# A change to a kernel

A Trainium2 kernel in Tile. Each change is traced through the code before it is run; then its result is given, and at the end why.

## The inputs

From the reference program:

~~~python
D_MODEL = 2048
BATCH = 1
SEQ = 512
DEPTH = 1
N_MIXERS = 2
GRID_W = 64
N_HEADS = 16
HEAD_DIM = D_MODEL // N_HEADS
WIN_H_MAX = 8
WIN_W = 16
CONV_WIDTH = 31
D_FF = 4 * D_MODEL
N_CONV_LAYERS = (DEPTH + N_MIXERS - 1) // N_MIXERS
N_NA_LAYERS = DEPTH // N_MIXERS
NORM_EPS = 1e-5
kernel_name = "hybrid_conformer_natten_encoder"
_drawn_inputs = setup_inputs
def setup_inputs(seed: int = 0) -> dict:
    key = jax.random.key(seed)
    ks = jax.random.split(key, 24)
    def nrm(k, shape, scale):
        return jax.random.normal(k, shape, jnp.float32) * scale
    d = D_MODEL
    return {
        "x": nrm(ks[0], (BATCH, SEQ, d), 1.0),
        "norm_mix_g": 1.0 + nrm(ks[1], (DEPTH, d), 0.02),
        "norm_ffn_g": 1.0 + nrm(ks[2], (DEPTH, d), 0.02),
        "final_norm_g": 1.0 + nrm(ks[3], (d,), 0.02),
        "conv_w_pw1": nrm(ks[4], (N_CONV_LAYERS, d, 2 * d), d ** -0.5),
        "conv_b_pw1": nrm(ks[5], (N_CONV_LAYERS, 2 * d), 0.02),
        "conv_w_dw": nrm(ks[6], (N_CONV_LAYERS, CONV_WIDTH, d), CONV_WIDTH ** -0.5),
        "conv_b_dw": nrm(ks[7], (N_CONV_LAYERS, d), 0.02),
        "conv_ln_g": 1.0 + nrm(ks[8], (N_CONV_LAYERS, d), 0.02),
        "conv_ln_b": nrm(ks[9], (N_CONV_LAYERS, d), 0.02),
        "conv_w_pw2": nrm(ks[10], (N_CONV_LAYERS, d, d), d ** -0.5),
        "conv_b_pw2": nrm(ks[11], (N_CONV_LAYERS, d), 0.02),
        "na_w_qkv": nrm(ks[12], (N_NA_LAYERS, d, 3 * d), d ** -0.5),
        "na_b_qkv": nrm(ks[13], (N_NA_LAYERS, 3 * d), 0.02),
        "na_rpb": nrm(ks[14], (N_NA_LAYERS, N_HEADS, 2 * WIN_H_MAX - 1, 2 * WIN_W - 1), 0.1),
        "na_w_o": nrm(ks[15], (N_NA_LAYERS, d, d), d ** -0.5),
        "na_b_o": nrm(ks[16], (N_NA_LAYERS, d), 0.02),
        "ffn_w_up": nrm(ks[17], (DEPTH, d, D_FF), d ** -0.5),
        "ffn_w_down": nrm(ks[18], (DEPTH, D_FF, d), D_FF ** -0.5),
    }
def setup_inputs(seed=0):
    import zlib
    import numpy as np
    out = dict(_drawn_inputs(seed))
    spreads = {}
    factors = {'norm_mix_g': 4.394,
     'norm_ffn_g': 3.32,
     'final_norm_g': 8.683,
     'conv_b_pw1': 4.394,
     'conv_ln_g': 4.199,
     'conv_ln_b': 4.88,
     'conv_b_pw2': 3.203,
     'conv_b_dw': 7.13}
    for name, (base, spread) in spreads.items():
        noise = np.random.default_rng([zlib.crc32(name.encode()), seed]).standard_normal(out[name].shape)
        drawn = base * np.exp(spread * noise) if base else spread * noise
        out[name] = __import__('jax').numpy.asarray(drawn.astype(out[name].dtype))
    for name, factor in factors.items():
        out[name] = (out[name] * factor).astype(out[name].dtype)
    return out
~~~

## The kernel

This version passes the check below.

~~~python
from contextlib import ExitStack
import concourse.bass as bass
import concourse.tile as tile
from concourse import mybir
from concourse.masks import make_identity
from concourse._compat import with_exitstack
F32 = mybir.dt.float32
F32R = mybir.dt.float32r
AF = mybir.ActivationFunctionType
ALU = mybir.AluOpType
PSUM = bass.MemoryType.PSUM
P = 128
T = 512
D = 2048
DFF = 8192
NK = D // P
CW = 31
HALF = CW // 2
UW = T + CW - 1
EPS = 1e-5
C_GMIX, C_GFFN, C_GFIN, C_BA, C_BG, C_BDW, C_LNG, C_LNB, C_BPW2 = (16 * i for i in range(9))
POOL_TAPS = 5
LAST_POOL, LAST_PE = 6, 11
FF_CHUNK = 1024
@with_exitstack
def conformer_layer(ctx: ExitStack, tc: tile.TileContext, xT, vecs, wdw, w1, w2, wup, wdn, outT):
    nc = tc.nc
    const = ctx.enter_context(tc.tile_pool(name="const", bufs=1))
    acts = ctx.enter_context(tc.tile_pool(name="acts", bufs=1))
    wpool = ctx.enter_context(tc.tile_pool(name="wpool", bufs=4))
    pp = ctx.enter_context(tc.tile_pool(name="pp", bufs=4, space=PSUM))
    vec = const.tile([P, 144], F32, name="vec")
    nc.scalar.dma_start(out=vec, in_=vecs)
    wd = const.tile([P, NK, CW], F32, name="wd")
    nc.scalar.dma_start(out=wd, in_=wdw)
    ident = const.tile([P, P], F32, name="ident")
    make_identity(nc, ident)
    ones = const.tile([P, P], F32, name="ones")
    nc.vector.memset(ones, 1.0)
    nmean = const.tile([P, P], F32, name="nmean")
    nc.vector.memset(nmean, -1.0 / P)
    mhalf = const.tile([P, 4], F32, name="mhalf")
    nc.vector.memset(mhalf, -0.5)
    def col(base, k):
        return vec[:, base + k : base + k + 1]
    pieces = []
    w1v = w1.rearrange("(k p) (s c) -> p s k c", p=P, s=2)
    for j in range(NK):
        for k in range(0, NK, 4):
            pieces.append((w1v[:, :, k : k + 4, j * P : (j + 1) * P], [P, 2, 4, P]))
    n_p1 = len(pieces)
    def wide(w, r0, c0):
        pieces.append((w[r0 : r0 + 2 * P, c0 : c0 + 512].rearrange("(k p) c -> p k c", p=P), [P, 2, 512]))
    for g in range(4):
        for k in range(0, NK, 2):
            wide(w2, k * P, g * 512)
    for c in range(DFF // FF_CHUNK):
        for g in range(FF_CHUNK // 512):
            for k in range(0, NK, 2):
                wide(wup, k * P, c * FF_CHUNK + g * 512)
        for g in range(4):
            for k in range(0, FF_CHUNK // P, 2):
                wide(wdn, c * FF_CHUNK + k * P, g * 512)
    raws, prepped = {}, {}
    state = {"raw": 0, "prep": 0}
    def fetch(upto):
        while state["raw"] < min(upto, len(pieces)):
            i = state["raw"]
            src, shape = pieces[i]
            r = wpool.tile(shape, F32, tag="wr", name=f"wr{i}")
            if len(shape) == 4:
                for s in range(2):
                    nc.sync.dma_start(out=r[:, s], in_=src[:, s])
            else:
                nc.sync.dma_start(out=r, in_=src)
            raws[i] = r
            state["raw"] += 1
    def prep(upto):
        fetch(upto + 2)
        while state["prep"] < min(upto, len(pieces)):
            i = state["prep"]
            shape = pieces[i][1]
            r = raws.pop(i)
            hi = wpool.tile(shape, F32R, tag="wh", name=f"wh{i}")
            lo = wpool.tile(shape, F32R, tag="wl", name=f"wl{i}")
            nc.scalar.copy(out=hi, in_=r)
            eng = nc.gpsimd if i < n_p1 else nc.vector
            eng.tensor_tensor(out=lo, in0=r, in1=hi.bitcast(F32), op=ALU.subtract)
            prepped[i] = (hi, lo)
            state["prep"] += 1
    def mm3(out, wh, wl, xh, xl, start, stop):
        nc.tensor.matmul(out, lhsT=wh, rhs=xh, start=start, stop=False)
        nc.tensor.matmul(out, lhsT=wh, rhs=xl, start=False, stop=False)
        nc.tensor.matmul(out, lhsT=wl, rhs=xh, start=False, stop=stop)
    def bank(tag, name):
        return pp.tile([P, T], F32, tag=tag, name=name)
    def spread(r, name, pool):
        dg = pool.tile([P, 4, P], F32, tag="diag", name=f"dg_{name}", bufs=1)
        nc.vector.tensor_tensor(
            out=dg,
            in0=ident[:, None, :].to_broadcast([P, 4, P]),
            in1=r[:, :, None].to_broadcast([P, 4, P]),
            op=ALU.mult,
        )
        b = bank("x", f"sp_{name}")
        nc.tensor.matmul(b, lhsT=ones, rhs=dg.rearrange("p a b -> p (a b)"), start=True, stop=True)
        return b
    def colsum(b, c0, parts):
        for t in range(4):
            for n, s in enumerate(parts):
                nc.tensor.matmul(
                    b[:, c0 + t : c0 + t + 1],
                    lhsT=s[:, t * P : (t + 1) * P],
                    rhs=ones[:, 0:1],
                    start=n == 0,
                    stop=n == len(parts) - 1,
                )
    def rms_scale(parts, name, pool):
        b = bank("x", f"cs_{name}")
        colsum(b, 0, parts)
        ms = pool.tile([P, 4], F32, tag="ms", name=f"ms_{name}", bufs=2)
        nc.vector.tensor_scalar(out=ms, in0=b[:, 0:4], scalar1=1.0 / D, scalar2=EPS, op0=ALU.mult, op1=ALU.add)
        r = pool.tile([P, 4], F32, tag="rr", name=f"rr_{name}", bufs=2)
        nc.gpsimd.tensor_tensor(out=r, in0=ms, in1=mhalf, op=ALU.pow)
        return spread(r, name, pool)
    p1 = ExitStack()
    ph1 = p1.enter_context(tc.tile_pool(name="ph1", bufs=2, reuse_waits="tile"))
    xg = [ph1.tile([P, 4, T], F32, tag=f"v{g}", name=f"x{g}", bufs=1) for g in range(4)]
    for g in range(4):
        nc.sync.dma_start(out=xg[g], in_=xT[g * 4 * P : (g + 1) * 4 * P].rearrange("(k p) t -> p k t", p=P))
        fetch(g + 1)
    ubuf = [ph1.tile([P, UW], F32, tag=f"u{i}", name=f"u{i}", bufs=1) for i in range(3)]
    for u in ubuf:
        nc.gpsimd.memset(u[:, 0:HALF], 0.0)
        nc.gpsimd.memset(u[:, HALF + T : UW], 0.0)
    def split_scaled(pool, tag, name, src, g):
        hi = pool.tile([P, T], F32R, tag=tag[0], name=f"{name}h", bufs=1)
        lo = pool.tile([P, T], F32R, tag=tag[1], name=f"{name}l", bufs=1)
        nc.scalar.activation(out=hi, in_=src, func=AF.Copy, scale=g)
        nc.vector.scalar_tensor_tensor(
            out=lo, in0=src, scalar=g, in1=hi.bitcast(F32), op0=ALU.mult, op1=ALU.subtract
        )
        return hi, lo
    ah, al = [], []
    for k in range(NK):
        if k % 4 == 0:
            prep(k // 4 + 1)
        hi, lo = split_scaled(acts, (f"a{2 * k}", f"a{2 * k + 1}"), f"hn{k}", xg[k // 4][:, k % 4, :], col(C_GMIX, k))
        ah.append(hi)
        al.append(lo)
    def pw1(j):
        pa, pg = bank("mm", f"pa{j}"), bank("mm", f"pg{j}")
        for k in range(0, NK, 4):
            i = 4 * j + k // 4
            prep(i + 4)
            wh, wl = prepped.pop(i)
            for kk in range(4):
                for s, b in ((0, pa), (1, pg)):
                    mm3(b, wh[:, s, kk], wl[:, s, kk], ah[k + kk], al[k + kk], k + kk == 0, k + kk == NK - 1)
        return pa, pg
    first = pw1(0)
    ss = None
    for k in range(NK):
        sq = ph1.tile([P, T], F32, tag="sq", name=f"sqx{k}")
        nc.scalar.activation(out=sq, in_=xg[k // 4][:, k % 4, :], func=AF.Square)
        if ss is None:
            ss = ph1.tile([P, T], F32, tag="S", name="ssx", bufs=1)
            nc.vector.tensor_copy(out=ss, in_=sq)
        else:
            nc.vector.tensor_add(out=ss, in0=ss, in1=sq)
    rbank = rms_scale([ss], "mix", ph1)
    rmix = ph1.tile([P, T], F32, name="rmix", bufs=1)
    nc.scalar.copy(out=rmix, in_=rbank)
    vg = [None] * 4
    nkt = None
    S = Q = None
    vlast = sqlast = None
    for j in range(NK):
        pa, pg = first if j == 0 else pw1(j)
        if j == NK - 3:
            dgw = ph1.tile([P, LAST_PE, P], F32, name="dgw", bufs=1)
            for n in range(LAST_PE):
                c = LAST_POOL + n
                nc.scalar.activation(out=dgw[:, n], in_=ident, func=AF.Copy, scale=wd[:, NK - 1, c : c + 1])
        tg = ph1.tile([P, T], F32, tag="tg", name=f"tg{j}", bufs=1)
        nc.vector.tensor_mul(out=tg, in0=pg, in1=rmix)
        nc.scalar.activation(out=tg, in_=tg, func=AF.Sigmoid, bias=col(C_BG, j))
        ta = ph1.tile([P, T], F32, tag="ta", name=f"ta{j}", bufs=1)
        nc.vector.tensor_mul(out=ta, in0=pa, in1=rmix)
        u = ubuf[j % 3]
        nc.vector.scalar_tensor_tensor(
            out=u[:, HALF : HALF + T], in0=ta, scalar=col(C_BA, j), in1=tg, op0=ALU.add, op1=ALU.mult
        )
        last = j == NK - 1
        npool = LAST_POOL if last else POOL_TAPS
        npe = LAST_PE if last else 0
        pc = nkt if j > 1 else None
        for n in range(npool):
            pm = ph1.tile([P, T], F32, tag="pm", name=f"pm{j}_{n}", bufs=3)
            if n == 0:
                nc.scalar.activation(
                    out=pm, in_=u[:, 0:T], func=AF.Identity, scale=wd[:, j, 0:1], bias=col(C_BDW, j)
                )
            else:
                nc.scalar.activation(out=pm, in_=u[:, n : n + T], func=AF.Copy, scale=wd[:, j, n : n + 1])
            if pc is None:
                pc = pm
            else:
                pn = ph1.tile([P, T], F32, tag="pc", name=f"pc{j}_{n}")
                nc.gpsimd.tensor_add(out=pn, in0=pc, in1=pm)
                pc = pn
        if npe:
            acce = bank("mm", "acce")
            for n in range(npe):
                c = npool + n
                nc.tensor.matmul(acce, lhsT=dgw[:, n], rhs=u[:, c : c + T], start=n == 0, stop=n == npe - 1)
        vt = ph1.tile([P, T], F32, tag="vt", name=f"vt{j}")
        chain = [bank("x", f"acc{j}a"), bank("x", f"acc{j}b")]
        n0 = npool + npe
        for n in range(n0, CW):
            acc = chain[(n - n0) % 2]
            if n < n0 + 2:
                nc.vector.tensor_scalar_mul(out=acc, in0=u[:, n : n + T], scalar1=wd[:, j, n : n + 1])
            else:
                nc.vector.scalar_tensor_tensor(
                    out=acc if n < CW - 1 else vt,
                    in0=u[:, n : n + T],
                    scalar=wd[:, j, n : n + 1],
                    in1=acc,
                    op0=ALU.mult,
                    op1=ALU.add,
                )
        other = chain[(CW - n0) % 2]
        nc.vector.tensor_add(out=vt, in0=vt, in1=other)
        if npe:
            nc.vector.tensor_add(out=vt, in0=vt, in1=acce)
        if j % 4 == 0:
            vg[j // 4] = ph1.tile([P, 4, T], F32, tag=f"v{j // 4}", name=f"v{j // 4}", bufs=1)
        v = vg[j // 4][:, j % 4, :]
        if last:
            nc.vector.tensor_add(out=v, in0=vt, in1=pc)
        else:
            nc.gpsimd.tensor_add(out=v, in0=vt, in1=pc)
        if j == 0:
            kb = bank("x", "kb")
            nc.tensor.matmul(kb, lhsT=nmean, rhs=v, start=True, stop=True)
            nkt = ph1.tile([P, T], F32, name="nkt", bufs=1)
            nc.scalar.copy(out=nkt, in_=kb)
        if j <= 1:
            nc.gpsimd.tensor_add(out=v, in0=v, in1=nkt)
        sq = ph1.tile([P, T], F32, tag="sq", name=f"sq{j}")
        nc.scalar.activation(out=sq, in_=v, func=AF.Square)
        if j == 0:
            S = ph1.tile([P, T], F32, tag="S", name="S", bufs=1)
            Q = ph1.tile([P, T], F32, tag="Q", name="Q", bufs=1)
            nc.gpsimd.tensor_copy(out=S, in_=v)
            nc.gpsimd.tensor_copy(out=Q, in_=sq)
        elif j < NK - 1:
            nc.gpsimd.tensor_add(out=S, in0=S, in1=v)
            nc.gpsimd.tensor_add(out=Q, in0=Q, in1=sq)
        else:
            vlast, sqlast = v, sq
    cb = bank("x", "lnsum")
    colsum(cb, 0, [S, vlast])
    colsum(cb, 4, [Q, sqlast])
    mean = ph1.tile([P, 4], F32, name="mean", bufs=1)
    nc.vector.tensor_scalar_mul(out=mean, in0=cb[:, 0:4], scalar1=1.0 / D)
    m2 = ph1.tile([P, 4], F32, name="m2", bufs=1)
    nc.vector.tensor_mul(out=m2, in0=mean, in1=mean)
    var = ph1.tile([P, 4], F32, name="var", bufs=1)
    nc.vector.scalar_tensor_tensor(out=var, in0=cb[:, 4:8], scalar=1.0 / D, in1=m2, op0=ALU.mult, op1=ALU.subtract)
    nc.vector.tensor_scalar(out=var, in0=var, scalar1=0.0, scalar2=EPS, op0=ALU.max, op1=ALU.add)
    lnr = ph1.tile([P, 4], F32, name="lnr", bufs=1)
    nc.gpsimd.tensor_tensor(out=lnr, in0=var, in1=mhalf, op=ALU.pow)
    lnm = ph1.tile([P, 4], F32, name="lnm", bufs=1)
    nc.vector.scalar_tensor_tensor(out=lnm, in0=mean, scalar=-1.0, in1=lnr, op0=ALU.mult, op1=ALU.mult)
    ra = spread(lnr, "lnr", ph1)
    rb = spread(lnm, "lnm", ph1)
    sh, sl = [], []
    for k in range(NK):
        v = vg[k // 4][:, k % 4, :]
        t = ph1.tile([P, T], F32, tag="pc", name=f"lt{k}")
        nc.vector.tensor_mul(out=t, in0=v, in1=ra)
        nc.vector.tensor_add(out=t, in0=t, in1=rb)
        s = ph1.tile([P, T], F32, tag="pm", name=f"ls{k}", bufs=3)
        nc.scalar.activation(out=s, in_=t, func=AF.Silu, scale=col(C_LNG, k), bias=col(C_LNB, k))
        hi = acts.tile([P, T], F32R, tag=f"a{2 * k}", name=f"sh{k}")
        lo = acts.tile([P, T], F32R, tag=f"a{2 * k + 1}", name=f"sl{k}")
        nc.scalar.copy(out=hi, in_=s)
        nc.vector.tensor_sub(out=lo, in0=s, in1=hi.bitcast(F32))
        sh.append(hi)
        sl.append(lo)
    p1.close()
    ph2 = ctx.enter_context(tc.tile_pool(name="ph2", bufs=2, reuse_waits="tile"))
    ng = {"n": 0}
    pi = {"i": n_p1}
    def group(nk, rows_hi, rows_lo):
        tag = "mm" if ng["n"] % 2 == 0 else "x"
        n = ng["n"]
        ng["n"] += 1
        banks = [bank(tag, f"g{n}_{m}") for m in range(4)]
        for k2 in range(0, nk, 2):
            i = pi["i"]
            pi["i"] += 1
            prep(i + 3)
            wh, wl = prepped.pop(i)
            for kk in range(2):
                k = k2 + kk
                for m in range(4):
                    c = slice(m * P, (m + 1) * P)
                    mm3(banks[m], wh[:, kk, c], wl[:, kk, c], rows_hi[k], rows_lo[k], k == 0, k == nk - 1)
        return banks
    hT = [ph2.tile([P, 4, T], F32, tag=f"h{g}", name=f"h{g}", bufs=1) for g in range(4)]
    for g in range(4):
        nc.sync.dma_start(out=hT[g], in_=xT[g * 4 * P : (g + 1) * 4 * P].rearrange("(k p) t -> p k t", p=P))
    gh, gl = [], []
    Q2 = ph2.tile([P, T], F32, tag="Q2", name="Q2", bufs=1)
    for g in range(4):
        banks = group(NK, sh, sl)
        for m in range(4):
            k = 4 * g + m
            h = hT[g][:, m, :]
            nc.vector.scalar_tensor_tensor(
                out=h, in0=banks[m], scalar=col(C_BPW2, k), in1=h, op0=ALU.add, op1=ALU.add
            )
            if g < 3:
                hi, lo = split_scaled(ph2, (f"b{2 * k}", f"b{2 * k + 1}"), f"g{k}", h, col(C_GFFN, k))
            else:
                hi, lo = split_scaled(acts, (f"a{16 + 2 * m}", f"a{17 + 2 * m}"), f"g{k}", h, col(C_GFFN, k))
            gh.append(hi)
            gl.append(lo)
            sq = ph2.tile([P, T], F32, tag="sq", name=f"sqh{k}")
            nc.scalar.activation(out=sq, in_=h, func=AF.Square)
            if k == 0:
                nc.gpsimd.tensor_copy(out=Q2, in_=sq)
            else:
                nc.gpsimd.tensor_add(out=Q2, in0=Q2, in1=sq)
    r2 = const.tile([P, T], F32, name="r2")
    n_chunks = DFF // FF_CHUNK
    kc = FF_CHUNK // P
    Q3 = ph2.tile([P, T], F32, tag="Q2", name="Q3", bufs=1)
    q3parts = [Q3]
    for c in range(n_chunks):
        zh, zl = [], []
        for g in range(kc // 4):
            banks = group(NK, gh, gl)
            if c == 0 and g == 0:
                rb2 = rms_scale([Q2], "ffn", ph2)
                nc.scalar.copy(out=r2, in_=rb2)
            for m in range(4):
                k = 4 * g + m
                t = acts.tile([P, T], F32, tag=f"a{24 + k % 3}", name=f"zt{c}_{k}")
                nc.vector.scalar_tensor_tensor(
                    out=t, in0=banks[m], scalar=0.0, in1=r2, op0=ALU.max, op1=ALU.mult
                )
                z = acts.tile([P, T], F32, tag=f"a{27 + k % 3}", name=f"z{c}_{k}")
                nc.scalar.activation(out=z, in_=t, func=AF.Square)
                hi = acts.tile([P, T], F32R, tag=f"a{2 * k}", name=f"zh{c}_{k}")
                lo = acts.tile([P, T], F32R, tag=f"a{2 * k + 1}", name=f"zl{c}_{k}")
                nc.scalar.copy(out=hi, in_=z)
                nc.vector.tensor_sub(out=lo, in0=z, in1=hi.bitcast(F32))
                zh.append(hi)
                zl.append(lo)
        for g in range(4):
            banks = group(kc, zh, zl)
            for m in range(4):
                k = 4 * g + m
                h = hT[g][:, m, :]
                nc.vector.tensor_add(out=h, in0=h, in1=banks[m])
                if c == n_chunks - 1:
                    sq = ph2.tile([P, T], F32, tag="sq", name=f"sqo{k}")
                    nc.scalar.activation(out=sq, in_=h, func=AF.Square)
                    if k == 0:
                        nc.vector.tensor_copy(out=Q3, in_=sq)
                    else:
                        nc.vector.tensor_add(out=Q3, in0=Q3, in1=sq)
    rf = rms_scale([Q3], "fin", ph2)
    for k in range(NK):
        h = hT[k // 4][:, k % 4, :]
        o = ph2.tile([P, T], F32, tag=f"b{k}", name=f"o{k}", bufs=1)
        nc.vector.scalar_tensor_tensor(out=o, in0=h, scalar=col(C_GFIN, k), in1=rf, op0=ALU.mult, op1=ALU.mult)
        nc.sync.dma_start(out=outT[k * P : (k + 1) * P], in_=o)
def kernel(**inputs):
    import numpy as np
    import concourse.bacc as bacc
    from concourse.bass_utils import run_bass_kernel_spmd
    a = {k: np.asarray(v) for k, v in inputs.items()}
    def cols(v):
        return v.reshape(-1, P).T
    arrays = {
        "xT": np.ascontiguousarray(a["x"][0].T),
        "vecs": np.ascontiguousarray(
            np.concatenate(
                [
                    cols(a["norm_mix_g"][0]),
                    cols(a["norm_ffn_g"][0]),
                    cols(a["final_norm_g"]),
                    cols(a["conv_b_pw1"][0]),
                    cols(a["conv_b_dw"][0]),
                    cols(a["conv_ln_g"][0]),
                    cols(a["conv_ln_b"][0]),
                    cols(a["conv_b_pw2"][0]),
                ],
                axis=1,
            )
        ),
        "wdw": np.ascontiguousarray(a["conv_w_dw"][0].reshape(CW, NK, P).transpose(2, 1, 0)),
        "w1": np.ascontiguousarray(a["conv_w_pw1"][0]),
        "w2": np.ascontiguousarray(a["conv_w_pw2"][0]),
        "wup": np.ascontiguousarray(a["ffn_w_up"][0]),
        "wdn": np.ascontiguousarray(a["ffn_w_down"][0]),
    }
    nc = bacc.Bacc("TRN2", target_bir_lowering=False, num_devices=1)
    args = [
        nc.dram_tensor(n, v.shape, mybir.dt.from_np(v.dtype), kind="ExternalInput").ap() for n, v in arrays.items()
    ]
    out = nc.dram_tensor("outT", (D, T), F32, kind="ExternalOutput").ap()
    with tile.TileContext(nc) as tc:
        conformer_layer(tc, *args, out)
    r = run_bass_kernel_spmd(nc, [arrays], core_ids=[0])
    return np.ascontiguousarray(r.results[0]["outT"].T)[None]
~~~

## The check

Each version is built for the chip and then run in the instruction-level simulator with its race detector on. The run must end, and the outputs must be finite and agree with the reference within bounds. A version can fail by a data race, a semaphore race, a deadlock, NaN or inf, wrong values, a read of memory that it has not written, or a refusal by the build. The simulator fills memory that was never written with NaN and refuses most reads of bytes that still belong to an earlier tile. Tile gives a tile its slot at its first write; tiles of one tag take their slots in the order in which the code first writes them, while other ready work may be reordered; a deadlock over slots is found when the kernel is built. The race detector takes semaphore waits and drains, with what follows from them, as order. Queue order serves between TensorE's matmuls and transposes, except in the row-tile case below; on another engine it does not order a compute instruction's write after an earlier compute instruction's read, whatever the distance. It also counts as data races, when nothing orders them, two engines on one PSUM bank and 32-partition quadrant, reads included; two matmuls from different row tiles of one tiling mode into one bank and quadrant; and two Pool instructions in which different Q7 cores both read or both write the same 16 partitions, the cores being counted from each operand's start partition. A wait on an engine's compute instruction covers its earlier compute instructions. Most reads of SBUF or PSUM bytes last written under another tensor's name are refused, padding included.

## Change 1, to the kernel above

~~~diff
--- before.py
+++ after.py
@@ -21,6 +21,9 @@
 C_GMIX, C_GFFN, C_GFIN, C_BA, C_BG, C_BDW, C_LNG, C_LNB, C_BPW2 = (16 * i for i in range(9))
 POOL_TAPS = 5
 LAST_POOL, LAST_PE = 6, 11
+PRO_PIECES = 8
+SHIFT_FROM = 4
+WARM = 30
 FF_CHUNK = 1024
 @with_exitstack
 def conformer_layer(ctx: ExitStack, tc: tile.TileContext, xT, vecs, wdw, w1, w2, wup, wdn, outT):
@@ -84,7 +87,7 @@
             hi = wpool.tile(shape, F32R, tag="wh", name=f"wh{i}")
             lo = wpool.tile(shape, F32R, tag="wl", name=f"wl{i}")
             nc.scalar.copy(out=hi, in_=r)
-            eng = nc.gpsimd if i < n_p1 else nc.vector
+            eng = nc.gpsimd if PRO_PIECES <= i < n_p1 + 6 else nc.vector
             eng.tensor_tensor(out=lo, in0=r, in1=hi.bitcast(F32), op=ALU.subtract)
             prepped[i] = (hi, lo)
             state["prep"] += 1
@@ -95,7 +98,7 @@
     def bank(tag, name):
         return pp.tile([P, T], F32, tag=tag, name=name)
     def spread(r, name, pool):
-        dg = pool.tile([P, 4, P], F32, tag="diag", name=f"dg_{name}", bufs=1)
+        dg = pool.tile([P, 4, P], F32, tag="diag", name=f"dg_{name}", bufs=2 if pool is ph1 else 1)
         nc.vector.tensor_tensor(
             out=dg,
             in0=ident[:, None, :].to_broadcast([P, 4, P]),
@@ -125,10 +128,18 @@
         return spread(r, name, pool)
     p1 = ExitStack()
     ph1 = p1.enter_context(tc.tile_pool(name="ph1", bufs=2, reuse_waits="tile"))
+    warm = bank("x", "warm")
+    for _ in range(WARM):
+        nc.tensor.matmul(warm[:, 0:P], lhsT=ones, rhs=ones, start=True, stop=True)
     xg = [ph1.tile([P, 4, T], F32, tag=f"v{g}", name=f"x{g}", bufs=1) for g in range(4)]
-    for g in range(4):
-        nc.sync.dma_start(out=xg[g], in_=xT[g * 4 * P : (g + 1) * 4 * P].rearrange("(k p) t -> p k t", p=P))
-        fetch(g + 1)
+    fetch(1)
+    for k0, n in ((0, 1), (1, 1), (2, 2), (4, 2), (6, 2), (8, 4), (12, 4)):
+        nc.sync.dma_start(
+            out=xg[k0 // 4][:, k0 % 4 : k0 % 4 + n, :],
+            in_=xT[k0 * P : (k0 + n) * P].rearrange("(k p) t -> p k t", p=P),
+        )
+        fetch({4: 2, 8: 3}.get(k0, 0))
+    fetch(4)
     ubuf = [ph1.tile([P, UW], F32, tag=f"u{i}", name=f"u{i}", bufs=1) for i in range(3)]
     for u in ubuf:
         nc.gpsimd.memset(u[:, 0:HALF], 0.0)
@@ -152,7 +163,7 @@
         pa, pg = bank("mm", f"pa{j}"), bank("mm", f"pg{j}")
         for k in range(0, NK, 4):
             i = 4 * j + k // 4
-            prep(i + 4)
+            prep(min(i + 4, n_p1))
             wh, wl = prepped.pop(i)
             for kk in range(4):
                 for s, b in ((0, pa), (1, pg)):
@@ -162,7 +173,7 @@
     ss = None
     for k in range(NK):
         sq = ph1.tile([P, T], F32, tag="sq", name=f"sqx{k}")
-        nc.scalar.activation(out=sq, in_=xg[k // 4][:, k % 4, :], func=AF.Square)
+        nc.gpsimd.tensor_mul(out=sq, in0=xg[k // 4][:, k % 4, :], in1=xg[k // 4][:, k % 4, :])
         if ss is None:
             ss = ph1.tile([P, T], F32, tag="S", name="ssx", bufs=1)
             nc.vector.tensor_copy(out=ss, in_=sq)
@@ -172,29 +183,25 @@
     rmix = ph1.tile([P, T], F32, name="rmix", bufs=1)
     nc.scalar.copy(out=rmix, in_=rbank)
     vg = [None] * 4
-    nkt = None
-    S = Q = None
-    vlast = sqlast = None
-    for j in range(NK):
-        pa, pg = first if j == 0 else pw1(j)
-        if j == NK - 3:
-            dgw = ph1.tile([P, LAST_PE, P], F32, name="dgw", bufs=1)
-            for n in range(LAST_PE):
-                c = LAST_POOL + n
-                nc.scalar.activation(out=dgw[:, n], in_=ident, func=AF.Copy, scale=wd[:, NK - 1, c : c + 1])
+    box = {}
+    def glu(j, pa, pg):
         tg = ph1.tile([P, T], F32, tag="tg", name=f"tg{j}", bufs=1)
         nc.vector.tensor_mul(out=tg, in0=pg, in1=rmix)
         nc.scalar.activation(out=tg, in_=tg, func=AF.Sigmoid, bias=col(C_BG, j))
+        if j == NK - 1:
+            nc.scalar.activation(out=box["tiny"], in_=tg[:, 0:1], func=AF.Silu)
         ta = ph1.tile([P, T], F32, tag="ta", name=f"ta{j}", bufs=1)
         nc.vector.tensor_mul(out=ta, in0=pa, in1=rmix)
         u = ubuf[j % 3]
         nc.vector.scalar_tensor_tensor(
             out=u[:, HALF : HALF + T], in0=ta, scalar=col(C_BA, j), in1=tg, op0=ALU.add, op1=ALU.mult
         )
+    def conv(j):
+        u = ubuf[j % 3]
         last = j == NK - 1
         npool = LAST_POOL if last else POOL_TAPS
         npe = LAST_PE if last else 0
-        pc = nkt if j > 1 else None
+        pc = box["nkt"] if j >= SHIFT_FROM else None
         for n in range(npool):
             pm = ph1.tile([P, T], F32, tag="pm", name=f"pm{j}_{n}", bufs=3)
             if n == 0:
@@ -213,7 +220,7 @@
             acce = bank("mm", "acce")
             for n in range(npe):
                 c = npool + n
-                nc.tensor.matmul(acce, lhsT=dgw[:, n], rhs=u[:, c : c + T], start=n == 0, stop=n == npe - 1)
+                nc.tensor.matmul(acce, lhsT=box["dgw"][:, n], rhs=u[:, c : c + T], start=n == 0, stop=n == npe - 1)
         vt = ph1.tile([P, T], F32, tag="vt", name=f"vt{j}")
         chain = [bank("x", f"acc{j}a"), bank("x", f"acc{j}b")]
         n0 = npool + npe
@@ -230,60 +237,93 @@
                     op0=ALU.mult,
                     op1=ALU.add,
                 )
-        other = chain[(CW - n0) % 2]
-        nc.vector.tensor_add(out=vt, in0=vt, in1=other)
-        if npe:
-            nc.vector.tensor_add(out=vt, in0=vt, in1=acce)
+        nc.vector.tensor_add(out=vt, in0=vt, in1=chain[(CW - n0) % 2])
         if j % 4 == 0:
             vg[j // 4] = ph1.tile([P, 4, T], F32, tag=f"v{j // 4}", name=f"v{j // 4}", bufs=1)
         v = vg[j // 4][:, j % 4, :]
         if last:
-            nc.vector.tensor_add(out=v, in0=vt, in1=pc)
+            nc.vector.tensor_add(out=vt, in0=vt, in1=pc)
+            nc.vector.tensor_add(out=v, in0=vt, in1=acce)
         else:
             nc.gpsimd.tensor_add(out=v, in0=vt, in1=pc)
-        if j == 0:
-            kb = bank("x", "kb")
-            nc.tensor.matmul(kb, lhsT=nmean, rhs=v, start=True, stop=True)
-            nkt = ph1.tile([P, T], F32, name="nkt", bufs=1)
-            nc.scalar.copy(out=nkt, in_=kb)
-        if j <= 1:
-            nc.gpsimd.tensor_add(out=v, in0=v, in1=nkt)
+    def shift():
+        kb = bank("x", "kb")
+        nc.tensor.matmul(kb, lhsT=nmean, rhs=vg[0][:, 0, :], start=True, stop=True)
+        box["nkt"] = ph1.tile([P, T], F32, name="nkt", bufs=1)
+        nc.scalar.copy(out=box["nkt"], in_=kb)
+    def sums(j):
+        v = vg[j // 4][:, j % 4, :]
+        if j < SHIFT_FROM:
+            nc.gpsimd.tensor_add(out=v, in0=v, in1=box["nkt"])
         sq = ph1.tile([P, T], F32, tag="sq", name=f"sq{j}")
         nc.scalar.activation(out=sq, in_=v, func=AF.Square)
         if j == 0:
-            S = ph1.tile([P, T], F32, tag="S", name="S", bufs=1)
-            Q = ph1.tile([P, T], F32, tag="Q", name="Q", bufs=1)
-            nc.gpsimd.tensor_copy(out=S, in_=v)
-            nc.gpsimd.tensor_copy(out=Q, in_=sq)
+            box["S"] = ph1.tile([P, T], F32, tag="S", name="S", bufs=1)
+            box["Q"] = ph1.tile([P, T], F32, tag="Q", name="Q", bufs=1)
+            nc.gpsimd.tensor_copy(out=box["S"], in_=v)
+            nc.gpsimd.tensor_copy(out=box["Q"], in_=sq)
         elif j < NK - 1:
-            nc.gpsimd.tensor_add(out=S, in0=S, in1=v)
-            nc.gpsimd.tensor_add(out=Q, in0=Q, in1=sq)
+            nc.gpsimd.tensor_add(out=box["S"], in0=box["S"], in1=v)
+            nc.gpsimd.tensor_add(out=box["Q"], in0=box["Q"], in1=sq)
         else:
-            vlast, sqlast = v, sq
+            box["last"] = (v, sq)
+    for j in range(NK):
+        banks = first if j == 0 else pw1(j)
+        glu(j, *banks)
+        if j == 3:
+            shift()
+            for i in range(3):
+                sums(i)
+        if j >= 1:
+            conv(j - 1)
+            if j >= 4:
+                sums(j - 1)
+        if j == NK - 3:
+            box["tiny"] = ph1.tile([P, 1], F32, name="tiny", bufs=1)
+            box["dgw"] = ph1.tile([P, LAST_PE, P], F32, name="dgw", bufs=1)
+            for n in range(LAST_PE):
+                c = LAST_POOL + n
+                nc.scalar.activation(out=box["dgw"][:, n], in_=ident, func=AF.Copy, scale=wd[:, NK - 1, c : c + 1])
+    conv(NK - 1)
+    sums(NK - 1)
+    prep(n_p1 + 4)
+    (vlast, sqlast), S, Q = box["last"], box["S"], box["Q"]
     cb = bank("x", "lnsum")
-    colsum(cb, 0, [S, vlast])
-    colsum(cb, 4, [Q, sqlast])
-    mean = ph1.tile([P, 4], F32, name="mean", bufs=1)
-    nc.vector.tensor_scalar_mul(out=mean, in0=cb[:, 0:4], scalar1=1.0 / D)
+    for n, (c0, part) in enumerate(((0, S), (4, Q), (0, vlast), (4, sqlast))):
+        for t in range(4):
+            nc.tensor.matmul(
+                cb[:, c0 + t : c0 + t + 1],
+                lhsT=part[:, t * P : (t + 1) * P],
+                rhs=ones[:, 0:1],
+                start=n == 0 and t == 0,
+                stop=n >= 2,
+                skip_group_check=True,
+            )
+    nmu = ph1.tile([P, 4], F32, name="nmu", bufs=1)
+    nc.vector.tensor_scalar_mul(out=nmu, in0=cb[:, 0:4], scalar1=-1.0 / D)
     m2 = ph1.tile([P, 4], F32, name="m2", bufs=1)
-    nc.vector.tensor_mul(out=m2, in0=mean, in1=mean)
+    nc.vector.tensor_mul(out=m2, in0=nmu, in1=nmu)
     var = ph1.tile([P, 4], F32, name="var", bufs=1)
     nc.vector.scalar_tensor_tensor(out=var, in0=cb[:, 4:8], scalar=1.0 / D, in1=m2, op0=ALU.mult, op1=ALU.subtract)
     nc.vector.tensor_scalar(out=var, in0=var, scalar1=0.0, scalar2=EPS, op0=ALU.max, op1=ALU.add)
     lnr = ph1.tile([P, 4], F32, name="lnr", bufs=1)
     nc.gpsimd.tensor_tensor(out=lnr, in0=var, in1=mhalf, op=ALU.pow)
-    lnm = ph1.tile([P, 4], F32, name="lnm", bufs=1)
-    nc.vector.scalar_tensor_tensor(out=lnm, in0=mean, scalar=-1.0, in1=lnr, op0=ALU.mult, op1=ALU.mult)
+    mub = spread(nmu, "mu", ph1)
+    mus = ph1.tile([P, T], F32, tag="S", name="mus", bufs=1)
+    nc.scalar.copy(out=mus, in_=mub)
     ra = spread(lnr, "lnr", ph1)
-    rb = spread(lnm, "lnm", ph1)
     sh, sl = [], []
     for k in range(NK):
         v = vg[k // 4][:, k % 4, :]
         t = ph1.tile([P, T], F32, tag="pc", name=f"lt{k}")
-        nc.vector.tensor_mul(out=t, in0=v, in1=ra)
-        nc.vector.tensor_add(out=t, in0=t, in1=rb)
+        if k < 2:
+            nc.vector.tensor_add(out=t, in0=v, in1=mus)
+        else:
+            nc.gpsimd.tensor_add(out=t, in0=v, in1=mus)
+        t2 = ph1.tile([P, T], F32, tag="vt", name=f"lu{k}")
+        nc.vector.tensor_mul(out=t2, in0=t, in1=ra)
         s = ph1.tile([P, T], F32, tag="pm", name=f"ls{k}", bufs=3)
-        nc.scalar.activation(out=s, in_=t, func=AF.Silu, scale=col(C_LNG, k), bias=col(C_LNB, k))
+        nc.scalar.activation(out=s, in_=t2, func=AF.Silu, scale=col(C_LNG, k), bias=col(C_LNB, k))
         hi = acts.tile([P, T], F32R, tag=f"a{2 * k}", name=f"sh{k}")
         lo = acts.tile([P, T], F32R, tag=f"a{2 * k + 1}", name=f"sl{k}")
         nc.scalar.copy(out=hi, in_=s)
@@ -294,7 +334,7 @@
     ph2 = ctx.enter_context(tc.tile_pool(name="ph2", bufs=2, reuse_waits="tile"))
     ng = {"n": 0}
     pi = {"i": n_p1}
-    def group(nk, rows_hi, rows_lo):
+    def group(nk, rows_hi, rows_lo, midway=None):
         tag = "mm" if ng["n"] % 2 == 0 else "x"
         n = ng["n"]
         ng["n"] += 1
@@ -303,6 +343,8 @@
             i = pi["i"]
             pi["i"] += 1
             prep(i + 3)
+            if midway is not None and k2 == nk // 2:
+                midway()
             wh, wl = prepped.pop(i)
             for kk in range(2):
                 k = k2 + kk
@@ -336,6 +378,8 @@
             else:
                 nc.gpsimd.tensor_add(out=Q2, in0=Q2, in1=sq)
     r2 = const.tile([P, T], F32, name="r2")
+    def ffn_scale():
+        nc.scalar.copy(out=r2, in_=rms_scale([Q2], "ffn", ph2))
     n_chunks = DFF // FF_CHUNK
     kc = FF_CHUNK // P
     Q3 = ph2.tile([P, T], F32, tag="Q2", name="Q3", bufs=1)
@@ -343,10 +387,7 @@
     for c in range(n_chunks):
         zh, zl = [], []
         for g in range(kc // 4):
-            banks = group(NK, gh, gl)
-            if c == 0 and g == 0:
-                rb2 = rms_scale([Q2], "ffn", ph2)
-                nc.scalar.copy(out=r2, in_=rb2)
+            banks = group(NK, gh, gl, ffn_scale if c == 0 and g == 0 else None)
             for m in range(4):
                 k = 4 * g + m
                 t = acts.tile([P, T], F32, tag=f"a{24 + k % 3}", name=f"zt{c}_{k}")
~~~

### Trace

1. The hunks in order.
- New constants: PRO_PIECES 8, SHIFT_FROM 4, WARM 30.
- `prep`: the `lo` subtract runs on gpsimd for pieces 8 to 69, on vector otherwise.
- `spread`: tag "diag" has 2 slots in ph1.
- `warm`: an "x" bank with 30 matmuls. The x loads are split into seven DMAs, with `fetch` calls between them.
- `pw1`: `prep(min(i + 4, n_p1))`.
- The squares of x move from scalar to gpsimd.
- The j loop is cut into `glu`, `conv`, `shift`, `sums`, with state in `box`, and is reordered.
- The last v adds `acce` last. `tiny` is new.
- The column sums share bank `cb` with one `start`. `nmu`, `mus` and `t2` replace `mean`, `lnm` and `rb`.
- `group` takes `midway`, and `ffn_scale` runs there.

2. Operands of the engine moves. `eng.tensor_tensor(out=lo, in0=r, in1=hi.bitcast(F32)...)` has SBUF operands only, so gpsimd is allowed for pieces 64 to 69, and vector for 0 to 7. `nc.gpsimd.tensor_mul(out=sq, in0=xg..., in1=xg...)` is SBUF too. The LayerNorm add on gpsimd reads `v` and `mus`; `mus` is a scalar-engine copy of the PSUM bank `mub`, so no gpsimd operand lies in PSUM. These are legal.

3. The x loads. Pairs (0,1),(1,1),(2,2) cover x0 slices 0 to 3; (4,2),(6,2) cover x1; (8,4) is x2; (12,4) is x3. Sixteen rows, no gap. `fetch` reaches 1, 2, 3, 4 in turn, and "wr" has 4 slots. `prep(3)` asks for `fetch(5)`, whose wr4 waits for the reads of wr0, issued in `prep(1)`. No cycle.

4. The warm-up. `warm[:, 0:P]` is written by `ones` times `ones`, `ones` having been memset before. It is never read. "x" has 4 slots, and "mm" plus "x" fill 8 banks as before.

5. Weights at the end of the first phase. For j = 15, i = 60..63, `min(i + 4, 64)` gives 64 throughout, and pieces 60 to 63 are prepared by then. `prep(n_p1 + 4)` prepares 64 to 67 after every phase-1 piece has been popped and its matmuls issued. "wh" needs 4 slots, all of which those matmuls release. `group` then pops 64 onward. No hang arises here.

6. SBUF in ph1 gains one 2048-byte "diag" slot and a tiny column, and loses `lnm`. Adding up: const about 6.2 KB, acts 65,536, wpool 49,152, ph1 about 80,000 bytes, near 200,900 in all against about 212,992. It fits. Ph2's tags do not grow.

7. The rotated loop, by hand. Which trip writes each slice of v, and which trip reads it?
- j = 0: `glu(0)`; no conv.
- j = 1: `glu(1)`, `conv(0)`. This creates v0 with tag "v0" and writes `vg[0][:, 0, :]`. The slot was x0's; its readers are the split and the squares, all earlier in the code.
- j = 2: `glu(2)`, `conv(1)` writes slice 1.
- j = 3: `glu(3)`, then `if j == 3:` `shift()` and `for i in range(3): sums(i)`, and only after that `if j >= 1:` `conv(j - 1)`, that is `conv(2)`.

`shift` reads slice 0, which is written. `sums(0)` and `sums(1)` read slices 0 and 1, both written. `sums(2)` takes `v = vg[0][:, 2, :]` and, since 2 < SHIFT_FROM, runs `nc.gpsimd.tensor_add(out=v, in0=v, in1=box["nkt"])`.

8. Does anything write slice 2 of v0 before that add? Slice j is written by the `tensor_add(out=v, in0=vt, in1=pc)` of `conv(j)` alone. `conv(2)` is traced after `sums(2)`. Dependencies follow the order of the code, so the later write waits for the earlier read rather than the reverse; no reordering of ready work can put it first. The bytes under slice 2 hold what the DMA wrote as x0 rows 256 to 383. That is another tensor's name, and v0 never wrote them. The read is therefore of another tile's data, on every schedule.

9. What follows from it, had the read been let through? Sums S and Q would take x row block 2 plus nkt instead of v2. `conv(2)` then overwrites slice 2 with pc starting from None, so v2 is never shifted by nkt; `sums` for j = 2 is not called again, since `if j >= 4` starts with `sums(3)`. Mean, variance and the normalised block 2 would all be wrong. This comes behind the refused read.

10. Other trips. j = 4: `conv(3)` then `sums(3)`, right order, with nkt added. j = 13: `conv(12)`, `sums(12)`, then `tiny` and `dgw` are created. j = 15: `glu(15)` writes `tiny`, made two trips earlier. `conv(15)` reads `dgw`, also written. With `u = ubuf[j % 3]`, `glu(3)` overwrites u0 after `conv(0)`, traced at j = 1; `conv(2)` reads u2, next written by `glu(5)`. The halves are intact.

11. Shared bank `cb`. `start` holds only at n = 0, t = 0; it clears the whole bank's bits, as the Trainium skill's PSUM page states. Columns 1 to 7 find clear bits and overwrite, and the later parts add. The parts for vlast and sqlast come after S and Q for the same columns. Sound.

12. LayerNorm. `nmu` = -mean, its square is mean squared, `t` = v - mean, and `t2` = t times `ra`, the same formula. `mus` takes tag "S" after S was read by `cb`'s matmuls, which precede `nmu`. Two "diag" slots serve two spreads.

13. `midway`. Group 4 uses "mm" banks; `cs_ffn` and its spread take "x" slots freed as group 3's results are consumed. Q2 is complete in code order, and r2 is written before the first `in1=r2`. Q3 first writes the tag in the last chunk. This closes.

14. Weighing. One fault is certain: `sums(2)` at j = 3 reads slice 2 of v0 before `conv(2)` writes it, over bytes last written as x0. Wrong statistics and an unshifted block lie behind it. No race, hang or refused operand was found ahead of it. The forecast is a refused read of memory that still holds another tile's data.

Verdict before the run: it reads memory that it has not written, or goes out of bounds (chance of passing: 3 in 100).

### Result

The version read memory that it had not written, or went out of bounds.

~~~text
RuntimeError: Attempt to read data for sbuf tensor v0_603 (id: 121) accessed memory that's potentially conflicting with
  - x0_116 (line 134, id: 12)
~~~

## Trying a fix

Step 8 of the trace found this fault: `v0_603` is v0, whose slice 2 `sums(2)` reads at j = 3 before `conv(2)` writes it, and `x0_116` is the earlier tile on those bytes. The repair must put `sums(2)` behind `conv(2)`, once only, leaving `shift` in place.

~~~diff
--- before.py
+++ after.py
@@ -273,9 +273,9 @@
         if j == 3:
             shift()
-            for i in range(3):
+            for i in range(2):
                 sums(i)
         if j >= 1:
             conv(j - 1)
-            if j >= 4:
+            if j >= 3:
                 sums(j - 1)
         if j == NK - 3:
~~~

At j = 3 only slices 0 and 1, both written, are summed before `conv(2)`; `sums(2)` follows it through the `if`. Every slice is then summed once, and slices 0 to 3 each get `nkt` once. No tile or slot is added. The risk left is a second fault behind the first, in the later column sums, the rotated banks or `midway`, none of which the stopped run reached. Their dependencies close on paper, so a pass is likely. Chance of passing: 90 in 100.

The patched version passed the check.

The pass confirms the order `conv(2)`, then `sums(2)`; the patched version was not run on a chip. The patch cures the fault and changes nothing else in the order of the calls. By the code, moving the whole catch-up block below `conv(j - 1)` would do too, with `shift()` traced later (not run), so `shift` need not stay in place. The forecast's "none of which the stopped run reached" is false of the rotated banks: `nkt`, which the refused add needs, comes from `conv(0)`, already run through its "x" banks.

## Why change 1 failed

The check's rule on bytes last written under another tensor's name decides the case; Tile takes dependencies in code order, so it cannot supply a producer traced later. In the original kernel each trip wrote its slice of v before any shift, square or sum read it.

A chip would be harmed too, by the code's arithmetic (not run): S and Q would take x block 2 plus nkt, while `conv(2)` leaves v2 unshifted.

The trace in hindsight. The forecast before the first run was right, and steps 7 and 8 decided it. Step 6 is incomplete: "near 200,900 in all" is right for the first phase, but it is not the peak. The second phase is larger: h 32,768, b0 to b23 49,152, Q2 2,048, sq 4,096 and diag 2,048 make 90,112 bytes, so the peak is about 211,000 of about 212,992. It still fits, and the change adds nothing there. Step 8 is too strong where it says that the add with `in1=pc` in `conv(j)` "alone" writes slice j: `sums(j)` also writes slices 0 to 3 in place, and slice 15 is written by the add with `in1=acce`. Its conclusion holds, since the in-place add of `sums(2)` reads the slice before it writes it. The wrong statistics of step 9 are a consequence, absent from the patched version. Its pass supports steps 3, 5, 11 and 13 in the simulator.

To carry over. When a loop is rotated so that a producer runs one trip late, list for each trip the slices already written and check every consumer call, catch-up loops included, against that list. In a reused slot, an unwritten slice holds the earlier tile's bytes where that tile wrote them.
